# A change to a kernel

A Trainium2 kernel in Tile. Each change is traced through the code before it is run; then its result is given, and at the end why.

## The inputs

From the reference program:

~~~python
D_MODEL = 1024
BATCH = 1
SEQ = 1024
DEPTH = 2
DEC_BATCH = 8
DEC_SEQ = 1
PAST_LEN = 512
PAGE_SIZE = 128
N_MIXERS = 2
N_A_LAYERS = (DEPTH + 1) // 2
N_B_LAYERS = DEPTH // 2
CHUNK = 128
D_SGU = D_MODEL
SGU_GROUPS = 8
SGU_GROUP_DIM = D_SGU // SGU_GROUPS
N_HEADS = 8
HEAD_DIM = D_MODEL // N_HEADS
N_KV_HEADS = 2
KV_GROUP = N_HEADS // N_KV_HEADS
N_IDX_HEADS = 8
IDX_DIM = 64
TOPK_MAX = 256
Q_BLOCK = 128
Q_COLS = N_HEADS * HEAD_DIM
KV_COLS = N_KV_HEADS * HEAD_DIM
QI_COLS = N_IDX_HEADS * IDX_DIM
PROJ_B = Q_COLS + 2 * KV_COLS + QI_COLS + IDX_DIM + N_IDX_HEADS
D_FF = 2816
CONV_W = 3
ALPHA = (2 * DEPTH) ** 0.25
BETA = (8 * DEPTH) ** -0.25
LN_EPS = 1e-5
N_MOD = 6
kernel_name = 'hybrid_sgu_dsa_convglu_step'
~~~

The reference program's inputs, by name, type and shape:

~~~text
x_prompt: float32 [1, 1024, 1024]
x_sample: float32 [8, 1, 1024]
cache_k: float32 [1, 40, 128, 2, 128]
cache_v: float32 [1, 40, 128, 2, 128]
cache_kidx: float32 [1, 40, 128, 64]
state_conv: float32 [2, 8, 2, 2816]
page_table: int32 [8, 4]
c_prompt: float32 [1, 1024]
c_sample: float32 [8, 1024]
w_ada: float32 [2, 1024, 6144]
b_ada: float32 [2, 6144]
ln_g: float32 [2, 2, 1024]
ln_b: float32 [2, 2, 1024]
sgu_w_in: float32 [1, 1024, 2048]
sgu_b_in: float32 [1, 2048]
sgu_norm_g: float32 [1, 1024]
sgu_norm_b: float32 [1, 1024]
sgu_w_s: float32 [1, 8, 128, 128]
sgu_b_s: float32 [1, 8, 128]
sgu_w_out: float32 [1, 1024, 1024]
dsa_w_in: float32 [1, 1024, 2120]
dsa_w_out: float32 [1, 1024, 1024]
ffn_w_up: float32 [2, 1024, 5632]
ffn_conv_w: float32 [2, 3, 2816]
ffn_conv_b: float32 [2, 2816]
ffn_w_down: float32 [2, 2816, 1024]
~~~

## The kernel

This version passes the check below. Parts that the changes do not touch are left out, as marked.

~~~python
from collections import deque
from contextlib import ExitStack
import concourse.bass as bass
import concourse.tile as tile
from concourse import mybir
from concourse._compat import with_exitstack
F32 = mybir.dt.float32
F32R = mybir.dt.float32r
I32 = mybir.dt.int32
BF = mybir.dt.bfloat16
AF = mybir.ActivationFunctionType
OP = mybir.AluOpType
AX = mybir.AxisListType
D = 1024
KT = 8
NPT = 1024
NB = 8
T = NPT + NB
F = 2816
FT = 22
ALPHA = 4.0 ** 0.25
EPS = 1e-5
CH = [(0, 384), (384, 384), (768, 264)]
NEG = -1.0e30
BIG = 3.0e38
SCALE = 128 ** -0.5
KEEP_P = 256
KEEP_S = 128
NS = 513
SLOT = 1032
PUMP = (3, 4, 4)
PKV, PQ, PL = 7, 8, 2
PLAN = [("V1", "V", (2, 4)), ("A1", "A", (3, 5)), ("V2", "V", (7,)), ("A2", "A", (6, "s"))]
WV, WA = 2, 2
SPIN = [(1, 1), (3, 3), (2, 2), (1, 1)]
LAG = (3, 3, 3, 2, 2, 2, 2, 2)
U0 = 3
SAT = (6, 0)
QE = "GV"
KEEP = (3, 3)
# ... lines 41 to 46 stand in the diff
def hybrid_step(
    ctx: ExitStack, tc: tile.TileContext,
    x_prompt, x_sample, cache_k, cache_v, cache_kidx, state_conv, page_table, c_prompt, c_sample,
    w_ada, b_ada, ln_g, ln_b, sgu_w_in, sgu_b_in, sgu_norm_g, sgu_norm_b, sgu_w_s, sgu_b_s, sgu_w_out,
    dsa_w_in, dsa_w_out, ffn_w_up, ffn_conv_w, ffn_conv_b, ffn_w_down,
    y_prompt, y_sample, o_kp, o_vp, o_kip, o_ks, o_vs, o_kis, o_sgu, o_convp, o_convs,
):
    nc = tc.nc
    V, A, G, PE, SP = nc.vector, nc.scalar, nc.gpsimd, nc.tensor, nc.sync
    big = ctx.enter_context(tc.tile_pool(name="big", bufs=1))
    rpool = ctx.enter_context(tc.tile_pool(name="rp", bufs=1))
    tp = ctx.enter_context(tc.tile_pool(name="tp", bufs=1))
    wp = ctx.enter_context(tc.tile_pool(name="wp", bufs=4))
    raws = ctx.enter_context(tc.tile_pool(name="raws", bufs=3))
    sm = ctx.enter_context(tc.tile_pool(name="sm", bufs=1))
    dram = ctx.enter_context(tc.tile_pool(name="dram", bufs=1, space=bass.MemoryType.DRAM))
    psum = ctx.enter_context(tc.tile_pool(name="psum", bufs=4, space=bass.MemoryType.PSUM))
    BUFS = {"T": 13, "P": 2, "E": 2}
    def Tt(name, dt=F32, tag="T", n=SLOT):
# ... lines 66 to 73 stand in the diff
        mm(out, w[1], x[0], False, last)
    def mm3m(out, w, x, first, last):
        mm(out, w[0], x[0], first, False)
        mm(out, w[1], x[0], False, False)
        mm(out, w[0], x[1], False, last)
    def f(ap):
        return ap.bitcast(F32)
    def split(hi, lo, src, e_hi, e_lo):
        if e_hi == "A":
            A.activation(hi, src, AF.Copy)
        elif e_hi == "G":
            G.tensor_scalar(hi, src, 1.0, 0.0, op0=OP.mult, op1=OP.add)
        else:
            V.tensor_copy(hi, src)
        (V if e_lo == "V" else G).tensor_tensor(lo, src, f(hi), op=OP.subtract)
    def load_w(src, cols, pool=None, eng="GG"):
        n = KT * cols
        raw = raws.tile([128, SLOT], F32, name="raw", tag="raw")
        SP.dma_start(raw[:, :n].rearrange("p (k c) -> p k c", k=KT), src.rearrange("(k p) c -> p k c", p=128))
        if pool:
            hi, lo = Tt("whi", F32R, pool), Tt("wlo", F32R, pool)
        else:
            hi = wp.tile([128, SLOT], F32R, name="whi", tag="W")
            lo = wp.tile([128, SLOT], F32R, name="wlo", tag="W")
        split(hi[:, :n], lo[:, :n], raw[:, :n], eng[0], eng[1])
        return (hi[:, :n].rearrange("p (k c) -> p k c", k=KT), lo[:, :n].rearrange("p (k c) -> p k c", k=KT))
    def load_rows(src, pool=None, eng="GG"):
        raw = raws.tile([128, SLOT], F32, name="raw", tag="raw")
        SP.dma_start(raw[:, :1024], src)
        if pool:
            hi, lo = Tt("whi", F32R, pool[0]), Tt("wlo", F32R, pool[1])
        else:
            hi = wp.tile([128, SLOT], F32R, name="whi", tag="W")
            lo = wp.tile([128, SLOT], F32R, name="wlo", tag="W")
        split(hi[:, :1024], lo[:, :1024], raw[:, :1024], eng[0], eng[1])
        return hi, lo
    Hh = big.tile([128, KT, T], F32R, name="Hh")
    Hl = big.tile([128, KT, T], F32R, name="Hl")
    def load_half(src, j, eng):
        raw = raws.tile([128, SLOT], F32, name="raw", tag="raw")
        SP.dma_start(raw[:, :512].rearrange("p (k c) -> p k c", k=4),
                     src[512 * j:512 * j + 512, :].rearrange("(k p) c -> p k c", p=128))
        w = wp.tile([128, SLOT], F32R, name="wh", tag="W")
        split(w[:, 0:512], w[:, 512:1024], raw[:, :512], eng[0], eng[1])
        return [w[:, 512 * i:512 * i + 512].rearrange("p (k c) -> p k c", k=4) for i in range(2)]
    fq = deque()
    def pump(n=1):
        for _ in range(n):
            if fq:
                fq.popleft()()
    def drain():
        while fq:
            fq.popleft()()
    def dense(w, cols, c, tag="A"):
        c0, n = CH[c]
        b = bank(tag)
        for k in range(KT):
            mm3(b[:cols, :n], (w[0][:, k, :cols], w[1][:, k, :cols]), (Hh[:, k, c0:c0 + n], Hl[:, k, c0:c0 + n]),
                k == 0, k == KT - 1)
        return b
# ... lines 134 to 144 left out
    G.affine_select(out=ident, in_=ident, pattern=[[-1, 128]], compare_op=OP.is_equal, fill=0.0, base=0,
                    channel_multiplier=1)
    mhalf = sm.tile([128, 1], F32, name="mhalf")
    V.memset(mhalf, -0.5)
    def tr(out, in_):
        PE.transpose(out, in_, ident[:in_.shape[0], :in_.shape[0]])
# ... lines 151 to 168 left out
    for src in rows:
        starts.append(NPAR)
        NPAR += src.shape[0]
# ... lines 172 to 174 left out
    def load_params():
        r = 0
        for src in rows:
            n, s = src.shape[0], 0
            while s < n:
                m = min(n - s, 128 - r % 128)
                i = r // 128
                A.dma_start(PROW[r % 128:r % 128 + m, i * 128:(i + 1) * 128], src[s:s + m, :])
# ... lines 183 to 190 left out
    def ada_round(L, r, mk):
        st = {}
        def step(k):
            if k == 0:
                st["b"] = bank("B")
            rw = [mk(), mk()]
            for half in range(2):
                SP.dma_start(rw[half][:, :1024],
                             w_ada[L, k * 128:(k + 1) * 128, 2048 * r + 1024 * half:2048 * r + 1024 * half + 1024])
            for g in range(4):
                PE.matmul(st["b"][32 * g:32 * g + 32, :512], SCT[:, k, :], rw[g // 2][:, (g % 2) * 512:(g % 2 + 1) * 512],
                          start=(k == 0), stop=(k == KT - 1), skip_group_check=True)
        def fin():
            S = mk()
            A.activation(S[:, :512], st["b"], AF.Copy)
            b2 = bank("B")
            for j in range(4):
                tr(b2[:, j * 128:(j + 1) * 128], S[:, j * 128:(j + 1) * 128])
            bb = PAR[:, pBADA + L * 48 + 16 * r:pBADA + L * 48 + 16 * r + 16].rearrange("p (g j) -> p g j", j=4)
            mo = MOD[L][:, 16 * r:16 * r + 16, :].rearrange("p (g j) c -> p g j c", j=4)
            src = b2.rearrange("p (j g c) -> p g j c", j=4, g=4)
            for g in range(4):
                V.tensor_tensor(mo[:, g], src[:, g, :, 0:9], bb[:, g].unsqueeze(2).to_broadcast([128, 4, 9]), op=OP.add)
        out = [lambda k=k: step(k) for k in range(KT)]
        out.append(fin)
        return out
    def rawmk():
        return raws.tile([128, SLOT], F32, name="raw", tag="raw")
# ... lines 219 to 222 left out
    def fetch_x(c):
        for j in blocks_of(c):
            XT[j] = rawmk() if c == 0 else Tt("xt")
# ... lines 226 to 236 left out
    def half_load(k, hh):
        w = Tt("adaw", tag="P" if k in (2, 5) else "T")
# ... lines 239 to 241 left out
    def half_step(k, w, b):
        for g in range(4):
            PE.matmul(b[32 * g:32 * g + 32, :256], SCT[:, k, :], w[:, 256 * g:256 * g + 256], start=(k == 0), stop=(k == KT - 1),
                      skip_group_check=True)
    def half_end(hh, b):
        S = Tt("adas")
        A.activation(S[:, :256], b[:, :256], AF.Copy)
        b2 = bank("B")
        for j in range(2):
            tr(b2[:, j * 128:(j + 1) * 128], S[:, j * 128:(j + 1) * 128])
        bb = PAR[:, pBADA:pBADA + 16].rearrange("p (s h g j) -> p h j s g", s=2, h=2, g=2)[:, hh]
        mo = MOD[0][:, 0:16, :].rearrange("p (s h g j) c -> p h j s g c", s=2, h=2, g=2)[:, hh]
        src = b2[:, :256].rearrange("p (j s g c) -> p j s g c", j=2, s=2, g=2)
        for j in range(2):
            for i in range(2):
                V.tensor_tensor(mo[:, j, i], src[:, j, i, :, 0:9], bb[:, j, i].unsqueeze(2).to_broadcast([128, 2, 9]), op=OP.add)
# ... lines 258 to 299 left out
    def apply(c, k, b, af, R, lo="G"):
# ... lines 301 to 303 left out
        ht = sm.tile([128, 384], F32, name="ht", tag="ht", bufs=2)
# ... lines 305 to 310 left out
        (V if lo == "V" else G).tensor_tensor(Hl[:, k, c0:c0 + n], ht[:, :n], f(Hh[:, k, c0:c0 + n]), op=OP.subtract)
# ... lines 312 to 323 left out
    def norm_block(src, j, nt, tag="B"):
        n = ntok(j)
        bb = [bank(tag), bank(tag)]
        for k in range(KT):
            tr(bb[k // 4][:n, (k % 4) * 128:(k % 4 + 1) * 128], src(k))
# ... lines 329 to 334 left out
    def ln_steps(R, c, af, after=None, tag="B", tags="EP"):
        st = {}
        def t1(j):
            st[j] = rawmk() if j % 3 == 2 else Tt("n", tag=tags[j % 3])
# ... lines 339 to 345 left out
        if after:
            out.append(after)
# ... lines 348 to 360 left out
    aw.append([half_load(k, 1) for k in range(KT)])
# ... lines 362 to 382 left out
    def sgu_consts():
        ws = Tt("ws")
        SP.dma_start(ws[:, :1024].rearrange("p (g s) -> p g s", g=8), sgu_w_s[0].rearrange("g t s -> t g s"))
        G.affine_select(out=ws[:, :1024].rearrange("p (g s) -> p g s", g=8), in_=ws[:, :1024].rearrange("p (g s) -> p g s", g=8),
                        pattern=[[0, 8], [-1, 128]], compare_op=OP.is_ge, fill=0.0, base=0, channel_multiplier=1)
        for i in range(2):
            b = bank("B")
            for g in range(4):
                tr(b[:, g * 128:(g + 1) * 128], ws[:, (4 * i + g) * 128:(4 * i + g + 1) * 128])
# ... lines 392 to 406 left out
    PSC = [sm.tile([128, FT, NB], F32, name=f"PSC{l}") for l in range(2)]
    def conv_state(l):
        srow = Tt("srow")
        src = state_conv[l].rearrange("b j (f p) -> (b j f) p", p=128)
        SP.dma_start(srow[:, :256].rearrange("p (a c) -> p a c", c=128), src[0:256, :].rearrange("(a p) c -> p a c", p=128))
        SP.dma_start(srow[:96, 256:384], src[256:352, :])
# ... lines 413 to 419 left out
        def cw(j):
            return PAR[:, pCW + (l * 3 + j) * FT:pCW + (l * 3 + j + 1) * FT].unsqueeze(2).to_broadcast([128, FT, NB])
# ... lines 422 to 424 left out
        V.tensor_tensor(PSC[l], PSC[l], t2, op=OP.add)
        V.tensor_tensor(PSC[l], PSC[l], PAR[:, pCB + l * FT:pCB + (l + 1) * FT].unsqueeze(2).to_broadcast([128, FT, NB]),
# ... lines 427 to 463 left out
    fq.extend(ada_round(0, 1, lambda: Tt("adaw", tag="P")))
# ... lines 465 to 487 left out
    def vmix(j):
        if j == 8:
            g0, g1 = rawmk(), rawmk()
# ... lines 491 to 495 left out
        mix(j, NT[j])
    for j in range(9):
        if j < 8:
            fq.append(lambda j=j: vnorm(j) if j == 0 else None)
        fq.append(lambda j=j: (vnorm(j + 1) if j < 8 else None, vmix(j)))
    U = {}
    def product(m, c):
        c0, n = CH[c]
        V.tensor_tensor(VT[m][:, c0:c0 + n], VT[m][:, c0:c0 + n], U[m][:, c0:c0 + n], op=OP.mult)
    for i in range(8, 16):
        m = i - 8
        U[m] = Tt("U", tag="PPTT"[m % 4])
        for c in range(3):
            b = dense(pieces[i], 128, c)
            c0, n = CH[c]
            A.activation(U[m][:, c0:c0 + n], b[:, :n], AF.Gelu_apprx_tanh, bias=PAR[:, pSBI + m:pSBI + 1 + m])
            pump(2 if i < 12 else 1)
            if i > 11:
                product(m, c)
            if i == 15:
                for k in range(8):
                    split(Hh[:, k, c0:c0 + n], Hl[:, k, c0:c0 + n], VT[k][:, c0:c0 + n], "A", "V")
        if i == 11:
            drain()
            for c in range(3):
                for k in range(4):
                    product(k, c)
            fq.extend(ada_round(0, 2, rawmk))
        zload(i + 2)
    drain()
    for i in range(18, 24):
        zload(i)
    gate = gates(0, 2, "g02")
    t64 = {}
    def accumulate(R, dt, c, b, gate):
        gp, gs = gate
        c0, n = CH[c]
        npr = min(n, NPT - c0)
        V.scalar_tensor_tensor(R[c][:, dt, :npr], b[:, :npr], gp[:, dt:dt + 1], R[c][:, dt, :npr], op0=OP.mult, op1=OP.add)
        if n > npr:
            if dt == 0:
                t64[0] = sm.tile([128, KT, NB], F32, name="t64", tag="t64")
            V.tensor_tensor(t64[0][:, dt, :], b[:, npr:n], gs[:, dt, :], op=OP.mult)
            if dt == KT - 1:
                V.tensor_tensor(R[c][:, :, npr:n], R[c][:, :, npr:n], t64[0], op=OP.add)
    def out_proj(pcs, R, gate, af):
        for c in range(3):
            for dt in range(8):
                b = dense(pcs[dt], 128, c)
                accumulate(R, dt, c, b, gate)
                pump(2)
            fq.extend(ln_steps(R, c, af))
    af = affine(0, 3, 0)
    out_proj([pieces[16 + d] for d in range(8)], R, gate, af)
    def conv_glu(l, R, gate, tail_af, last, slow, prefetch=None):
        up = ffn_w_up[l]
        keep = KEEP[l]
        seven = l in SEVEN
        def last_t(ff):
            return ff < FT - 1 or keep == 3
        def row_tags(ff):
            if not seven:
                return "TT" if last_t(ff) else None
            return "TT" if ff < 2 else ("PE" if ff == 2 else ("PT" if ff < FT - 2 else None))
        wl = {}
        def wload(ff, s):
            if ff >= FT:
                return
            if s < 2:
                wl[ff, s] = load_w(up[:, s * F + ff * 128:s * F + (ff + 1) * 128], 128, pool="T" if ff == 1 else None)
            else:
                wl[ff, s] = load_rows(ffn_w_down[l, ff * 128:(ff + 1) * 128, :], pool=row_tags(ff), eng="AG" if seven and ff >= S0 else "GG")
        alast = sm.tile([128, 10, FT], F32, name="alast", tag="x2")
        gg = {}
        dq = deque()
        def down(grp, c, dt):
            c0, n = CH[c]
            b = bank("B")
            for i, ff in enumerate(grp):
                w = wl[ff, 2]
                mm3(b[:, :n], [x[:, dt * 128:(dt + 1) * 128] for x in w], [x[:, c0:c0 + n] for x in gg[ff]],
                    i == 0, i == len(grp) - 1)
            accumulate(R, dt, c, b, gate)
        def dpump(n):
            for _ in range(n):
                if dq:
                    dq.popleft()()
        tick = [0]
        def background():
            pump(2)
            tick[0] += 1
            if slow and not fq and tick[0] % 4 == 0:
                slow.popleft()()
        class Tile:
            pass
        tiles = {}
        def parts(ff):
            t = tiles[ff] = Tile()
            As, Cc = Tt("As", tag="E"), Tt("Cc", tag="P")
            gh, gl = Tt("gh", F32R), Tt("gl", F32R, "T" if last_t(ff) else "P")
            gg[ff] = (gh, gl)
            w0, w1, w2 = (PAR[:, pCW + (l * 3 + j) * FT + ff:pCW + (l * 3 + j) * FT + ff + 1] for j in range(3))
            cb = PAR[:, pCB + l * FT + ff:pCB + l * FT + ff + 1]
            def gate_part(c):
                c0, n = CH[c]
                npr = min(n, NPT - c0)
                b = dense(wl[ff, 0], 128, c)
                A.activation(As[:, c0:c0 + n], b[:, :n], AF.Copy)
                A.activation(Cc[:, c0:c0 + npr], b[:, :npr], AF.Identity, scale=w2, bias=cb)
                if n > npr:
                    V.scalar_tensor_tensor(Cc[:, NPT:T], b[:, npr:n], w2, PSC[l][:, ff, :], op0=OP.mult, op1=OP.add)
                for d, w in ((1, w1), (2, w0)):
                    a0 = max(c0, d)
                    V.scalar_tensor_tensor(Cc[:, a0:c0 + npr], As[:, a0 - d:c0 + npr - d], w, Cc[:, a0:c0 + npr],
                                           op0=OP.mult, op1=OP.add)
                A.activation(Cc[:, c0:c0 + n], Cc[:, c0:c0 + n], AF.Gelu_apprx_tanh)
            def up_part(c):
                c0, n = CH[c]
                b = dense(wl[ff, 1], 128, c)
                V.tensor_tensor(Cc[:, c0:c0 + n], b[:, :n], Cc[:, c0:c0 + n], op=OP.mult)
                split(gh[:, c0:c0 + n], gl[:, c0:c0 + n], Cc[:, c0:c0 + n], "A", "V")
            def finish():
                A.activation(alast[:, :, ff], As[:, 1022:1032], AF.Copy)
                if ff < FT - keep:
                    dq.extend(lambda c=c, dt=dt, ff=ff: down([ff], c, dt) for c in range(3) for dt in range(8))
            t.a, t.u, t.finish = gate_part, up_part, finish
        FB = {}
        def form(i, part, k):
            if (k, part) not in FB:
                FB[k, part] = Tt(f"F{k}{part}", F32R)
            return FB[k, part][:, i * TH:(i + 1) * TH]
        def form_steps():
            def X(i, j, k):
                return [f(x[:, 4 * i + k, j * TH:(j + 1) * TH]) for x in (Hh, Hl)]
            st = {}
            def sums(k):
                x11, x12, x21, x22 = (X(i, j, k) for i in range(2) for j in range(2))
                st[k] = rawmk()
                t1, t2, t4 = (st[k][:, i * TH:(i + 1) * TH] for i in range(3))
                V.tensor_tensor(t1, x12[0], x11[0], op=OP.subtract)
                V.tensor_tensor(t1, t1, x12[1], op=OP.add)
                V.tensor_tensor(t1, t1, x11[1], op=OP.subtract)
                V.tensor_tensor(t2, x22[0], t1, op=OP.subtract)
                V.tensor_tensor(t2, t2, x22[1], op=OP.add)
                G.tensor_tensor(t4, x21[0], t2, op=OP.subtract)
                G.tensor_tensor(t4, t4, x21[1], op=OP.add)
            def parts_of(k):
                form(0, 0, k), form(0, 1, k)
                split(FB[k, 0], FB[k, 1], st[k], "A", "V")
            def third(k):
                x12, x22 = X(0, 1, k), X(1, 1, k)
                d = sm.tile([128, 384], F32, name="d", tag="ht", bufs=2)[:, :TH]
                V.tensor_tensor(d, x22[0], x12[0], op=OP.subtract)
                V.tensor_tensor(d, d, x22[1], op=OP.add)
                V.tensor_tensor(d, d, x12[1], op=OP.subtract)
                split(Hh[:, k, TH:2 * TH], Hl[:, k, TH:2 * TH], d, "A", "V")
            return deque([lambda k=k, g=g: g(k) for k in range(4) for g in (sums, parts_of)] + [lambda k=k: third(k) for k in range(4)])
        raw_w, ops = {}, {}
        def wraw(ff, s):
            if ff < FT:
                t = raws.tile([128, SLOT], F32, name="raw", tag="raw")
# ... lines 657 to 694 stand in the diff
            u2 = sm.tile([128, 384], F32, name="u2", tag="ht", bufs=2)[:, :TH]
            w0, w1, w2 = (PAR[:, pCW + (l * 3 + j) * FT + ff:pCW + (l * 3 + j) * FT + ff + 1] for j in range(3))
            cb = PAR[:, pCB + l * FT + ff:pCB + l * FT + ff + 1]
            a, u, r = slice(0, TH), slice(TH, 2 * TH), slice(2 * TH, T)
            nr = NPT - 2 * TH
            def x(i, j):
                return [[H[:, 4 * i + k, j * TH:(j + 1) * TH] for k in range(4)] for H in (Hh, Hl)]
            def t(i):
                return [[form(i, part, k) for k in range(4)] for part in range(2)]
            def W(name):
                return ops[ff, name]
            def conv(c0, n, src, at):
                for d, w in ((1, w1), (2, w0)):
                    o = max(0, d - at)
                    V.scalar_tensor_tensor(Cc[:, c0 + o:c0 + n], src[:, at + o - d:at + n - d], w, Cc[:, c0 + o:c0 + n],
                                           op0=OP.mult, op1=OP.add)
# ... lines 711 to 755 stand in the diff
            conv(TH, TH, As, 2)
            gelu(u)
            V.scalar_tensor_tensor(Cc[:, 2 * TH:2 * TH + 1], As[:, TH + 1:TH + 2], w1, Cc[:, 2 * TH:2 * TH + 1], op0=OP.mult, op1=OP.add)
# ... lines 759 to 782 stand in the diff
            wload(*s)
        seq = [(ff, p) for ff in range(2) for p in ("a0", "a1", "u0", "u1")] + [(ff, p) for ff in range(2) for p in ("a2", "u2")] \
            + [(ff, p) for ff in range(2, S0 if seven else FT) for p in ("a0", "a1", "a2", "u0", "u1", "u2")]
        forms = form_steps() if seven else deque()
        for ff, p in seq:
            if ff not in tiles:
                parts(ff)
            if (ff, p) == (0, "a2"):
                drain()
            getattr(tiles[ff], p[0])(int(p[1]))
            dpump(4)
            background()
            if ff > 1 and forms:
                if len(forms) > 4 or (ff, p[0]) == (S0 - 1, "u") and p != "u0":
                    forms.popleft()()
                    if len(forms) < 4:
                        forms.popleft()()
            n = ff + 2 if ff == 0 else ff + 1
            if p == "a2" and ff != 1:
                if seven and n >= S0:
                    wraw(n, 0)
                else:
                    wload(n, 0)
            if p == "u2":
                if ff != 1:
                    if seven and n >= S0:
                        wraw(n, 1)
                    else:
                        wload(n, 1)
                if not seven or ff + 1 < S0:
# ... lines 813 to 822 stand in the diff
            slow.popleft()()
        if prefetch:
            prefetch()
        for c in range(3):
            for dt in range(8):
                down(list(range(FT - keep, FT)), c, dt)
                pump(2)
            if tail_af:
                fq.extend(ln_steps(R, c, tail_af, (lambda c=c: last(c)) if last else None, "A", "TT" if seven else "EE"))
            else:
                last(c)
        al = alast.rearrange("p t f -> p (t f)")
        b = bank("B")
        tr(b[:110, 0:128], al[:, 0:110])
        tr(b[:110, 128:256], al[:, 110:220])
        ao = Tt("ao")
        V.tensor_copy(ao[:110, :256], b[:110, :256])
        SP.dma_start(o_convp[l, 0].rearrange("j (f p) -> (j f) p", p=128), ao[0:44, 0:128])
        for s in range(NB):
            t = s + 2
            SP.dma_start(o_convs[l, s, 1].rearrange("(f p) -> f p", p=128),
                         ao[(t % 5) * 22:(t % 5) * 22 + 22, (t // 5) * 128:(t // 5 + 1) * 128])
    gate = gates(0, 5, "g05")
    slow = deque(x for r in range(3) for x in ada_round(1, r, rawmk))
    xsp = [dram.tile([128, KT, CH[c][1]], F32, name=f"xsp{c}") for c in range(3)]
    af_box = {}
    spilled = []
    def spill(c):
        SP.dma_start(xsp[c], R[c])
        spilled.append(c)
    class Lazy:
        def __iter__(self):
            if "v" not in af_box:
                af_box["v"] = affine(1, 0, 1)
            return iter(af_box["v"])
    dwin = dsa_w_in[0]
    dcols = [(2048, 72)] + [(1536 + 128 * i, 128) for i in range(4)] + [(1024 + 128 * i, 128) for i in range(4)] \
        + [(128 * i, 128) for i in range(8)]
    pcs = {}
    def dload(i):
        if i < len(dcols):
            o, n = dcols[i]
            pcs[i] = load_w(dwin[:, o:o + n], n, [None, None, "T", "T", "P"][i] if i < 5 else None, eng=QE if i >= 9 else "GG")
    conv_glu(0, R, gate, Lazy(), spill, slow, lambda: (dload(0), dload(1)))
    misc = Tt("misc")
    at = [0]
    def carve(n, p=128):
        v = misc[:p, at[0]:at[0] + n]
        at[0] += n
        return v
    cmin, m01, bits, pows = carve(128), carve(256), carve(31).bitcast(I32), carve(31)
    onec, rmask, rep, ET, PN = carve(1), carve(8), carve(128, 8), carve(128, 8), carve(128, 8)
    WI, OS8, WM = carve(64), carve(64), carve(8)
    QSI = sm.tile([64, 8, 32], F32, name="QSI", tag="x1")
    WI = WI.rearrange("p (b c) -> p b c", b=8)
    OS8 = OS8.rearrange("p (b c) -> p b c", b=8)
    V.memset(cmin, BIG)
    G.affine_select(out=cmin, in_=cmin, pattern=[[-1, 128]], compare_op=OP.is_ge, fill=-BIG, base=0, channel_multiplier=1)
    V.memset(m01[:, 0:128], 0.0)
    V.tensor_scalar(m01[:, 128:256], cmin, 0.0, NEG, op0=OP.is_lt, op1=OP.mult)
# ... lines 883 to 888 left out
    G.affine_select(out=rv, in_=rv, pattern=[[-32, 4], [-8, 2]], compare_op=OP.is_ge, fill=0.0, base=0, channel_multiplier=1)
    G.affine_select(out=rv, in_=rv, pattern=[[32, 4], [8, 2]], compare_op=OP.is_ge, fill=0.0, base=7, channel_multiplier=-1)
# ... lines 891 to 894 left out
        G.affine_select(out=rr[:, :, e, :], in_=rr[:, :, e, :], pattern=[[0, 4], [1, 8]], compare_op=OP.is_equal, fill=0.0, base=0,
                        channel_multiplier=-1)
# ... lines 897 to 899 left out
    junk = Tt("junk", BF, n=2 * SLOT)
# ... lines 901 to 907 left out
    V.tensor_scalar(pidx, pidx, 32.0, iop, op0=OP.mult, op1=OP.add)
# ... lines 909 to 911 left out
    def gather(dst, src, s):
        G.indirect_dma_start(out=dst, out_offset=None, in_=src,
# ... lines 914 to 916 left out
    def ki_part(c):
# ... lines 918 to 922 left out
        V.tensor_tensor(KIl[0:64, c0:c0 + npr], b[0:64, :npr], f(KIh[0:64, c0:c0 + npr]), op=OP.subtract)
# ... lines 924 to 927 left out
    def ki_rows(c):
        jj = [j for j in blocks_of(c) if j < 8]
        m = len(jj)
        KWt = rawmk()[:, :m * 72].rearrange("p (a c) -> p a c", c=72)
# ... lines 932 to 937 left out
        if c == 2:
# ... lines 939 to 941 left out
            kis = rawmk()[:8, :64]
# ... lines 943 to 947 left out
    def qi_part(t, c):
# ... lines 949 to 954 left out
        V.tensor_tensor(QI[c][64:128, h0, :npr], b[0:64, :npr], f(QI[c][0:64, h0, :npr]), op=OP.subtract)
        V.tensor_tensor(QI[c][0:64, h1, :npr], b[64:128, :npr], f(QI[c][64:128, h1, :npr]), op=OP.subtract)
# ... lines 957 to 961 left out
    def S(b):
        if b not in Spk:
            Spk[b] = Tt(f"S{b}"), 0
# ... lines 965 to 970 left out
    def idx_steps(b):
        def step(h, s, n):
            p = bank("A" if b < 6 else "B")
            q = QI[b // 3][:, h, (b % 3) * 128:(b % 3 + 1) * 128]
            mm(p[:, :n], q, KIh[:, s:s + n], True, False)
            mm(p[:, :n], q, KIl[:, s:s + n], False, True)
            rl = raws.tile([128, SLOT], F32, name="raw", tag="raw")
            A.activation(rl[:, :n], p[:, :n], AF.Relu, scale=0.125)
            if h == 0:
                V.tensor_scalar(S(b)[:, s:s + n], rl[:, :n], WI[:, b, h:h + 1], None, op0=OP.mult)
            else:
                V.scalar_tensor_tensor(S(b)[:, s:s + n], rl[:, :n], WI[:, b, h:h + 1], S(b)[:, s:s + n], op0=OP.mult, op1=OP.add)
        def diag():
            V.tensor_tensor(S(b)[:, b * 128:], S(b)[:, b * 128:], cmin, op=OP.min)
        return [lambda h=h, s=s, n=n: step(h, s, n) for h in range(8) for s, n in segs(128 * (b + 1))] + [diag]
    def search(name, items, eng):
# ... lines 987 to 992 left out
        if eng == "V":
            def counts(c):
                for i, (_, x, n, W, K) in enumerate(items):
                    V.tensor_scalar(junkV[:n, :W], x, c if c == 0.0 else f(c[:n, i:i + 1]), 0.0, op0=OP.is_ge, op1=OP.add,
# ... lines 997 to 1019 left out
        else:
            def counts(c, scale):
                for i, (_, x, n, W, K) in enumerate(items):
                    A.activation(junkA[:n, :W], x, AF.Sign, bias=c if c == 0.0 else f(c[:n, i:i + 1]),
# ... lines 1024 to 1028 left out
            G.tensor_tensor(acc, cnt, lim, op=OP.subtract)
# ... lines 1030 to 1037 left out
            for i in range(30, -1, -1):
# ... lines 1039 to 1041 left out
                G.tensor_tensor(acc, cnt, lim, op=OP.subtract)
# ... lines 1043 to 1045 left out
        for i, (key, x, n, W, K) in enumerate(items):
# ... lines 1047 to 1049 left out
            lock.append(1)
            cum = Tt("cum", tag="E")
            if eng == "A":
                yield V.tensor_scalar(cum[:n, :W], x, f(ti), 0.0, op0=OP.is_gt, op1=OP.add, accum_out=ci)
                V.tensor_scalar(bi, ci, K - 0.5, si, op0=OP.is_ge, op1=OP.mult)
                V.tensor_tensor(ti, ti, bi, op=OP.add)
            yield V.tensor_scalar(cum[:n, :W], x, f(ti), 0.0, op0=OP.is_gt, op1=OP.add, accum_out=ci)
            V.tensor_scalar(ai, ci, -1.0, float(K), op0=OP.mult, op1=OP.add)
            eq = Tt("eq", tag="E")
            yield V.tensor_scalar(eq[:n, :W], x, f(ti), None, op0=OP.is_equal)
            yield V.tensor_tensor_scan(cum[:n, :W], onec[:n].to_broadcast([n, W]), eq[:n, :W], 0.0, op0=OP.mult, op1=OP.add)
            yield V.scalar_tensor_tensor(eq[:n, :W], cum[:n, :W], ai, eq[:n, :W], op0=OP.is_gt, op1=OP.mult)
            yield V.scalar_tensor_tensor(x, x, f(ti), eq[:n, :W], op0=OP.is_lt, op1=OP.add)
# ... lines 1063 to 1076 left out
    def sample_scores():
# ... lines 1078 to 1082 left out
        def pair(ss):
# ... lines 1084 to 1093 left out
            for i, s in enumerate(ss):
                r0, e = 32 * (s // 2), s % 2
                PE.matmul(st["p"][r0:r0 + 32, :512], QSI[:, s, :], kt[0:64, i * 512:(i + 1) * 512], start=(e == 0), stop=(e == 1),
                          skip_group_check=True)
        def end():
            SS = Spk[3][0][:, 512:1026]
            rl = rawmk()
            A.activation(rl[:, :512], st["p"], AF.Relu, scale=0.125)
            pn = bank("B")
            for s in range(NB):
                r0, e = 32 * (s // 2), s % 2
                PE.matmul(pn[r0:r0 + 32, :8], QSI[:, s, :], kiT, start=(e == 0), stop=(e == 1), skip_group_check=True)
# ... lines 1106 to 1120 left out
    def starts(key):
        ready.add(key)
        for name, eng, keys in PLAN:
            if key in keys and ready.issuperset(keys):
                items = [(k, S(k), 128, 128 * (k + 1), KEEP_P) if k != "s" else (k, Spk[3][0][:8, 512:512 + NS], 8, NS, KEEP_S)
                         for k in keys]
                sq[eng].append(search(name, items, eng))
    for i in range(2, 5):
        dload(i)
    for c in range(3):
# ... lines 1131 to 1141 left out
        fq.append(lambda c=c: ki_rows(c))
        for b in blocks_of(c):
            if 2 <= b < 8:
                fq.extend(idx_steps(b))
                fq.append(lambda b=b: starts(b))
# ... lines 1147 to 1150 left out
    ksr, vsr = rawmk()[:8, :256], sm.tile([8, 256], F32, name="vsr", tag="x2")
    def kv_rows(kf, keep, srow, o_p, o_s):
        dst = []
        def go(i):
            if i % 2 == 0:
                dst.append(Tt("KO", tag="E") if keep is None else Tt("VO"))
                if keep is not None:
                    keep.append(dst[-1])
# ... lines 1159 to 1173 left out
    for w in range(2):
        kf = [Tt("kf0", tag="P"), Tt("kf1", tag="P")]
        for kvh in range(2):
            i = 5 + 2 * w + kvh
            if w == 0:
                kh, kl = Tt("kh", F32R), Tt("kl", F32R)
                KTs.append((kh, kl))
            for c in range(3):
# ... lines 1182 to 1184 left out
                if w == 0:
                    G.tensor_scalar(kh[:, c0:c0 + n], kf[kvh][:, c0:c0 + n], 1.0, 0.0, op0=OP.mult, op1=OP.add)
                    G.tensor_tensor(kl[:, c0:c0 + n], kf[kvh][:, c0:c0 + n], f(kh[:, c0:c0 + n]), op=OP.subtract)
# ... lines 1188 to 1212 left out
    def start_units(src, chunks, out, depth):
        seq = [(i, j) for i in range(8) for j in range(2)]
        wt, bk = {}, {}
        def load(n):
            if n < 16:
                i, j = seq[n]
                wt[n] = load_half(src[:, i * 128:(i + 1) * 128], j, QE)
# ... lines 1220 to 1233 left out
    def mask(b):
        return m01[:, 128:256] if b == 0 else (m01 if b == 1 else S(b))
    def qk_head(b, h):
        W = 128 * (b + 1)
        if h == 0:
            qh, ql = Tt("qh", F32R, "P"), Tt("ql", F32R, "P")
            qv = [x[:, :1024].rearrange("p (h t) -> p h t", h=8) for x in (qh, ql)]
            split(qv[0], qv[1], Q[b // 3][:, :, (b % 3) * 128:(b % 3 + 1) * 128], "G", "G")
# ... lines 1242 to 1244 left out
        if W <= 384 and h % 4 < 2:
            L = sm.tile([128, 384], F32, name="L", tag="ht", bufs=2)
        else:
            L = wp.tile([128, SLOT], F32, name="L", tag="W")
        Lt[b, h] = L
        mx = sm.tile([128, 4], F32, name="mx", tag="mx", bufs=8)
        sg = segs(W)
# ... lines 1252 to 1256 left out
        A.activation(L[:, :W], L[:, :W], AF.Exp, bias=mx[:, len(sg) - 1:len(sg)], scale=-1.0, accum_out=mx[:, 3:4])
        V.reciprocal(mx[:, 3:4], mx[:, 3:4])
        G.tensor_scalar(L[:, :W], L[:, :W], mx[:, 3:4], 0.0, op0=OP.mult, op1=OP.add)
    def pv_head(b, h):
# ... lines 1261 to 1264 left out
        for k0 in range(0, b + 1, 4):
# ... lines 1266 to 1269 left out
            ph = rawmk()
# ... lines 1271 to 1275 left out
        if i == 3:
# ... lines 1277 to 1279 left out
            V.tensor_tensor(dl, ov, f(dh), op=OP.subtract)
    def sample_attention():
# ... lines 1282 to 1303 left out
        def scores(ss):
            if "p" not in st:
                st["p"] = bank("A")
            for v in range(2):
                for s in ss:
                    r0, first = 32 * (s // 2), s % 2 == 0 and v == 0
                    PE.matmul(st["p"][r0:r0 + 32, :512], qsa[:, s, v, :], st["kt", s][:, v * 512:(v + 1) * 512], start=first, stop=False,
                              skip_group_check=True)
        def softmax():
# ... lines 1313 to 1315 left out
            for s in range(NB):
                for v in range(2):
                    r0, e = 32 * (s // 2), s % 2
                    PE.matmul(pn[r0:r0 + 32, :8], qsa[:, s, v, :], knT[:, v, :], start=(e == 0 and v == 0), stop=(e == 1 and v == 1),
                              skip_group_check=True)
            for j in range(4):
                PE.matmul(p[32 * j:32 * j + 32, :512], ET[:, 32 * j:32 * j + 32], SS[:8, :512], start=False, stop=True,
                          skip_group_check=True)
# ... lines 1324 to 1334 left out
        def transposed():
# ... lines 1336 to 1338 left out
            st["PT"] = KT2[0]
            A.activation(st["PT"][:, :512], b, AF.Copy)
# ... lines 1341 to 1344 left out
        def values(ss):
# ... lines 1346 to 1354 left out
            for r in range(4):
                for s in ss:
                    PE.matmul(od(s), st["PT"][:, r * 128 + 32 * (s // 2):r * 128 + 32 * (s // 2) + 32], kc[s][:, r * 256:(r + 1) * 256],
                              start=(r == 0), stop=False, skip_group_check=True)
            for s in ss:
                PE.matmul(od(s), PN[:, 32 * (s // 2):32 * (s // 2) + 32], vsr, start=False, stop=True, skip_group_check=True)
        def end():
# ... lines 1362 to 1366 left out
            for i in range(4):
                bh, v = divmod(i, 2)
                for e in range(2):
                    src = b[:, i * 128:(i + 1) * 128].rearrange("p (j r) -> p j r", j=4)[:, e::2, 8 * e + 4 * v:8 * e + 4 * v + 4]
                    V.tensor_copy(OS8[:, 4 * v:4 * v + 4, 4 * bh + e:4 * bh + e + 3:2], src.rearrange("p j g -> p g j"))
            split(Hh[:, :, NPT:T], Hl[:, :, NPT:T], OS8, "A", "V")
# ... lines 1373 to 1384 left out
    def start_out(c):
        start_units(dwo, (c,), lambda dt, c, b: accumulate(R1, dt, c, b, gate12), 1)
        units.append(lambda: fq.extend(ln_steps(R1, c, af13, tags="EE")))
    heads = [(b, h) for b in range(8) for h in range(8)]
    late = deque()
    for i, (b, h) in enumerate(heads):
# ... lines 1391 to 1399 left out
        late.append((b, h))
# ... lines 1401 to 1428 left out
    def final(c):
        if c == 0:
            for i, src in enumerate((ln_g, ln_b)):
                gbt[i] = raws.tile([128, SLOT], F32, name="raw", tag="raw")
                SP.dma_start(gbt[i][:, :D], bass.AP(tensor=src.tensor, offset=src.offset + 3 * D, ap=[[0, 128], [1, D]]))
# ... lines 1434 to 1445 left out
        for j in blocks_of(c):
            fq.append(lambda j=j: go(j))
# ... lines 1448 to 1454 left out
def kernel(**inputs):
# ... lines 1456 to 1461 left out
    for name in _INS:
        a = _np.ascontiguousarray(inputs[name])
        arrays[f"in_{name}_dram"] = a
        args.append(nc.dram_tensor(f"in_{name}_dram", a.shape, mybir.dt.from_np(a.dtype), kind="ExternalInput").ap())
    for i, shape in enumerate(_OUTS):
        args.append(nc.dram_tensor(f"out_{i}_dram", shape, F32, kind="ExternalOutput").ap())
# ... lines 1468 to 1471 left out
~~~

## The check

Each version is built for the chip and then run in the instruction-level simulator with its race detector on. The run must end, and the outputs must be finite and agree with the reference within bounds. A version can fail by a data race, a semaphore race, a deadlock, NaN or inf, wrong values, a read of memory that it has not written, or a refusal by the build. The simulator fills memory that was never written with NaN and refuses most reads of bytes that still belong to an earlier tile. Tile gives a tile its slot at its first write; tiles of one tag take their slots in the order in which the code first writes them, while other ready work may be reordered; a deadlock over slots is found when the kernel is built.

## Change 1, to the kernel above

~~~diff
--- before.py
+++ after.py
@@ -41,6 +41,7 @@
 SEVEN = (1,)
 TH = 344
 S0 = 4
+DP = (0, 2, 2, 2, 3, 3, 3, 3, 3, 3, 0)
 HY = 640
 TB = (1, 4, 7)
 @with_exitstack
@@ -66,8 +67,12 @@
         return tp.tile([128, n], dt, name=name, tag=tag, bufs=BUFS[tag])
     def bank(tag="A"):
         return psum.tile([128, 512], F32, name="ps" + tag, tag="ps" + tag)
+    pin = [False]
+    def pinned(i):
+        if pin[0]:
+            tc.keep_in_program_order(i)
     def mm(out, l, r, start, stop):
-        PE.matmul(out, l, r, start=start, stop=stop)
+        pinned(PE.matmul(out, l, r, start=start, stop=stop))
     def mm3(out, w, x, first, last):
         mm(out, w[0], x[0], first, False)
         mm(out, w[0], x[1], False, False)
@@ -657,38 +662,34 @@
                 SP.dma_start(t[:, :1024].rearrange("p (k c) -> p k c", k=KT),
                              up[:, s * F + ff * 128:s * F + (ff + 1) * 128].rearrange("(k p) c -> p k c", p=128))
                 raw_w[ff, s] = [t[:, 0:512], t[:, 512:1024]]
-        def operand(ff, g):
+        def sums(ff, g):
             if ff >= FT:
                 return
             (a11, a12), (a21, a22) = raw_w[ff, 0], raw_w[ff, 1]
-            def slot(name):
-                t = wp.tile([128, SLOT], F32R, name="ws", tag="W")
-                hi, lo = t[:, 0:512], t[:, 512:1024]
-                ops[ff, name] = [x.rearrange("p (k c) -> p k c", k=4) for x in (hi, lo)]
-                return hi, lo
-            todo = []
-            if g in (0, 2, 4, 5):
-                name, src = {0: ("A11", a11), 2: ("A12", a12), 4: ("A21", a21), 5: ("A22", a22)}[g]
-                todo.append((*slot(name), src))
+            sf = Tt("sf", tag="P") if ff > S0 else rawmk()
+            x, y = sf[:, 0:512], sf[:, 512:1024]
+            if g == 1:
+                G.tensor_tensor(x, a21, a22, op=OP.add)
+                G.tensor_tensor(y, x, a11, op=OP.subtract)
             else:
-                sf = Tt("sf", tag="P") if ff > S0 else rawmk()
-                x, y = sf[:, 0:512], sf[:, 512:1024]
-                if g == 1:
-                    G.tensor_tensor(x, a21, a22, op=OP.add)
-                    G.tensor_tensor(y, x, a11, op=OP.subtract)
-                else:
-                    G.tensor_tensor(x, a11, a21, op=OP.subtract)
-                    G.tensor_tensor(y, a12, a22, op=OP.subtract)
-                    G.tensor_tensor(y, y, x, op=OP.add)
-                todo += [(*slot(f"S{g}"), x), (*slot(f"S{g + 1}"), y)]
-            for hi, lo, src in todo:
-                split(hi, lo, src, "A", "G")
+                G.tensor_tensor(x, a11, a21, op=OP.subtract)
+                G.tensor_tensor(y, a12, a22, op=OP.subtract)
+                G.tensor_tensor(y, y, x, op=OP.add)
+            raw_w[ff, f"S{g}"], raw_w[ff, f"S{g + 1}"] = x, y
+        def operand(ff, name):
+            if ff >= FT:
+                return
+            src = raw_w[ff, int(name[1]) - 1][int(name[2]) - 1] if name[0] == "A" else raw_w[ff, name]
+            t = wp.tile([128, SLOT], F32R, name="ws", tag="W")
+            hi, lo = t[:, 0:512], t[:, 512:1024]
+            ops[ff, name] = [x.rearrange("p (k c) -> p k c", k=4) for x in (hi, lo)]
+            split(hi, lo, src, "A", "G")
         def half_product(b, w, xs, first, last=True):
             for k in range(4):
                 x = [x[k] for x in xs]
                 for n, (i, j) in enumerate(((0, 0), (0, 1), (1, 0))):
-                    PE.matmul(b[:, :TH], w[i][:, k, :], x[j], start=first and k == 0 and n == 0, stop=last and k == 3 and n == 2,
-                              skip_group_check=True)
+                    pinned(PE.matmul(b[:, :TH], w[i][:, k, :], x[j], start=first and k == 0 and n == 0, stop=last and k == 3 and n == 2,
+                                     skip_group_check=True))
         def seven_tile(ff):
             Cc, X = Tt("Cc", tag="E"), Tt("X", tag="E")
             As, p5 = X[:, 0:TH + 2], X[:, TH + 2:2 * TH + 2]
@@ -711,45 +712,49 @@
             def gelu(s):
                 A.activation(Cc[:, s], Cc[:, s], AF.Gelu_apprx_tanh)
             def ends(s):
-                split(gg[ff][0][:, s], gg[ff][1][:, s], Cc[:, s], "A", "G")
+                split(gg[ff][0][:, s], gg[ff][1][:, s], Cc[:, s], "A", "V")
             def step(n):
-                dpump((0, 4, 4, 4, 4, 4, 4, 0)[n - 1])
+                dpump(n)
                 background()
             ba = bank("A")
             half_product(ba, W("A11"), x(0, 0), True)
             A.activation(u2, ba[:, :TH], AF.Copy)
+            step(DP[0])
             be = bank("A")
             half_product(be, W("A11"), x(0, 2), True)
-            step(1)
+            step(DP[1])
+            operand(ff, "S3")
             bb = bank("A")
             half_product(bb, W("S1"), t(0), True)
             A.activation(p5, bb[:, :TH], AF.Copy)
-            step(2)
-            operand(ff, 3)
+            step(DP[2])
+            operand(ff, "S4")
+            wraw(ff + 1, 0)
             bd = bank("A")
             half_product(bd, W("S2"), t(1), True)
             V.tensor_tensor(u2, bd[:, :TH], u2, op=OP.add)
-            step(3)
-            wraw(ff + 1, 0)
-            operand(ff, 4)
+            step(DP[3])
+            operand(ff, "A21")
             half_product(ba, W("A12"), x(1, 0), False)
             A.activation(Cc[:, a], ba[:, :TH], AF.Identity, scale=w2, bias=cb)
             V.tensor_copy(As[:, 0:2], ba[:, TH - 2:TH])
             conv(0, TH, ba, 0)
             gelu(a)
+            step(DP[4])
             half_product(be, W("A12"), x(1, 2), False)
             A.activation(Cc[:, 2 * TH:NPT], be[:, :nr], AF.Identity, scale=w2, bias=cb)
             V.scalar_tensor_tensor(Cc[:, NPT:T], be[:, nr:TH], w2, PSC[l][:, ff, :], op0=OP.mult, op1=OP.add)
             conv(2 * TH, nr, be, 0)
             A.activation(alast[:, :, ff], be[:, nr - 2:TH], AF.Copy)
-            step(4)
-            operand(ff, 5)
+            step(DP[5])
+            operand(ff, "A22")
             wraw(ff + 1, 1)
             bc = bank("A")
             half_product(bc, W("S3"), [[H[:, k, u] for k in range(4)] for H in (Hh, Hl)], True)
             V.tensor_tensor(p5, bc[:, :TH], p5, op=OP.add)
-            step(5)
-            operand(ff + 1, 0)
+            step(DP[6])
+            operand(ff + 1, "A11")
+            sums(ff + 1, 1)
             half_product(bb, W("S4"), x(1, 1), False)
             V.tensor_tensor(As[:, 2:TH + 2], bb[:, :TH], u2, op=OP.add)
             A.activation(Cc[:, u], As[:, 2:TH + 2], AF.Identity, scale=w2, bias=cb)
@@ -759,24 +764,27 @@
             V.scalar_tensor_tensor(Cc[:, 2 * TH:2 * TH + 2], As[:, TH:TH + 2], w0, Cc[:, 2 * TH:2 * TH + 2], op0=OP.mult, op1=OP.add)
             gelu(r)
             G.tensor_tensor(p5, p5, u2, op=OP.add)
-            step(6)
-            wload(ff, 2)
+            step(DP[7])
+            operand(ff + 1, "S1")
             bg = bank("A")
             half_product(bg, W("A21"), x(0, 2), True)
-            step(7)
-            operand(ff + 1, 1)
+            step(DP[8])
+            operand(ff + 1, "S2")
             half_product(bc, W("A22"), t(2), False)
             V.tensor_tensor(u2, bc[:, :TH], u2, op=OP.add)
-            half_product(bg, W("A22"), x(1, 2), False)
             gg[ff] = (Tt("gh", F32R), Tt("gl", F32R))
             V.tensor_tensor(Cc[:, u], p5, Cc[:, u], op=OP.mult)
             ends(u)
             V.tensor_tensor(Cc[:, a], u2, Cc[:, a], op=OP.mult)
             ends(a)
+            step(DP[9])
+            wload(ff, 2)
+            half_product(bg, W("A22"), x(1, 2), False)
             V.tensor_tensor(Cc[:, r], bg[:, :TH], Cc[:, r], op=OP.mult)
             ends(r)
-            step(8)
-            operand(ff + 1, 2)
+            step(DP[10])
+            operand(ff + 1, "A12")
+            sums(ff + 1, 3)
             if ff < FT - keep:
                 dq.extend(lambda c=c, dt=dt, ff=ff: down([ff], c, dt) for c in range(3) for dt in range(8))
         for s in ((0, 0), (0, 1), (1, 0), (1, 1), (0, 2)):
@@ -813,10 +821,16 @@
                     wload(ff + 1, 2)
                 tiles[ff].finish()
         if seven:
-            for i in range(3):
-                operand(S0, i)
+            operand(S0, "A11")
+            sums(S0, 1)
+            operand(S0, "S1")
+            operand(S0, "S2")
+            operand(S0, "A12")
+            sums(S0, 3)
+            pin[0] = True
             for ff in range(S0, FT):
                 seven_tile(ff)
+            pin[0] = False
         dpump(100)
         drain()
         while slow:
~~~

### Trace

1. The hunks, in order.
   - `DP` is added: eleven pump counts.
   - `pin`, `pinned` and `tc.keep_in_program_order` wrap the matmuls in `mm` and `half_product`.
   - The old `operand(ff, g)` splits into `sums(ff, g)` (tile `sf`, tag "P", or raw for ff = 4) and `operand(ff, name)` (one "W" slot).
   - `seven_tile`: operands, `wraw`, `wload(ff, 2)` and steps move; the last `bg` product moves behind the `gh`/`gl` writes; the `lo` part in `ends` goes from G to V.
   - The prologue lists the first four operands singly and sets `pin` around the loop.

2. Names. "A21" gives `raw_w[ff, 1][0]` = a21 and "A12" gives `raw_w[ff, 0][1]` = a12. "S1".."S4" are stored by `sums` under the same keys. Each `sums` stands before its operands: in the prologue `sums(S0, 1)` precedes S1 and S2, and `sums(S0, 3)` precedes S3 in tile 4. S4 is still y = a12 − a22 + x. For ff = 22 both functions return at once. `DP` has indices 0 to 10, each used once; the sum is 0+2+2+2+18+0 = 24, exactly the 24 `down` calls that one tile queues.

3. "W" (4 slots), tile 4. The prologue fills A11, S1, S2, A12. S3 needs A11's slot; A11's readers, `ba` and `be`, are already issued. S4 takes S1's slot after `bb`, A21 takes S2's after `bd`, and A22 takes A12's after the second `be` product. Then A11(5) follows S3 (`bc` done), S1(5) follows S4 (`bb` done), S2(5) follows A21 (`bg` first half), and A12(5) follows A22, at the end after the last `bg` product. Every reuse follows the last reader in code order; tiles 5 to 19 repeat this.

4. Tiles 20 and 21: `row_tags` gives None for ff ≥ 20, so the rows go into "W". First-write order is A11(21), S1(21), S2(21), whi(20), wlo(20), A12(21), S3(21) and so on. Can this lock? whi(20) needs A22(20)'s slot, whose last reader `half_product(bg, W("A22"), x(1, 2), False)` stands after the `wload`. That product needs neither whi nor wlo, so PE reaches it. wlo(20) then waits for A11(21), freed by `ba` and `be` of tile 21, which also need nothing later. With whi and wlo(20) held to the end, two slots rotate: A12 after S1 (`bb`), S3 after S2 (`bd`), S4 after A12 (`be`), A21 after S3 (`bc`), A22 after S4 (`bb` second), whi(21) after A21, wlo(21) after A22. The pinned PE order is ba, be, bb, bd, ba, be, bc, bb, bg, bc, bg, and each product's operand depends only on earlier ones. No cycle. The old order also needed a delayed operand here: S2(21) after `be`(21).

5. "P" (2 slots). New order: sf1(ff+1), whi(ff), sf3(ff+1). At the start of tile 5 whi(4) and sf3(5) are held. sf1(6) takes sf3(5)'s place after the S3 and S4 splits. whi(5) takes whi(4)'s, free once the 24 downs are issued by `step(DP[9])`, or sf1(6)'s after the S2 split. sf3(6) takes the remaining one. At tile 20 whi(19) stays held, since 19 is not below FT − 3; sf1(21) and sf3(21) share the other slot in turn, the latter after S2(21)'s split, which needs only `bg` A21(20). Tile 4 uses raw for both sums, and sf1(5) takes the slot of a finished `Cc`. This closes.

6. "T" (13 slots). The eight `FB` tiles stay. With gh, gl, wlo of the previous tile that is 11; gh and gl make 13. wlo(ff) must then wait for a previous tile's slot; `wload(ff, 2)` stands right after `step(DP[9])`, where the last downs of ff − 1 are issued. At 19 the downs of 18 are finished the same way. At 20 the rows are in "W", so gh and gl make 13. At 21 gh needs a form tile, freed by `half_product(bc, W("A22"), t(2), False)`, which comes before gh. Any further "T" residents are in lines left out, but the previous order reached the same demand.

7. "raw" (3 slots). Prologue: w(4,0), w(4,1), sf1, sf3; sf3 waits for the S1 and S2 splits, which need W slots from tile 3's finished weights. In tile 4 `wraw(5, 0)` takes w(4,0), whose last readers, A12 and `sums(4, 3)`, are already written. `wraw(5, 1)` and the rows load follow sf3 and w(4,1), read last by A22. In tile 20 the rows' raw is held until wlo(20) is written, during tile 21; w(21,0) and w(21,1) already have their slots, and only rows(21) comes after. Progress remains.

8. bc takes bd's bank after the `u2` add, or ba's; bg takes one of the remaining freed ones. bg lives across bc's last product: at that point bc and bg are live, and the next tile's ba and be find two banks. bd of the next tile may need bg's, freed by the `Cc[:, r]` multiply, which waits on nothing later. Does `start` clear another group? The Trainium skill's PSUM page says `first_mm` clears its bank and quadrants; each product here has its own bank, and the second half uses `start=False` onto set bits, as intended. Downs use psB.

9. "E": X and Cc. X is first written by p5, then Cc by the first Identity. X(ff+1) waits for X(ff) or Cc(ff), and the half products read neither: they can wait on them through bank release. p5, u2 and As keep their arithmetic order: bc is read into p5 before its second product, then into u2.

10. `ends` on V subtracts two SBUF inputs that both start at partition 0, with a write to SBUF. The Trainium skill's VectorE page ties the hang to inputs starting in different quadrants, so it does not arise. f32r output is what the old G subtract wrote.

11. Pinning. A down of ff − 1, now pinned at `DP[1]` of tile ff, needs whi and wlo(ff−1). These need earlier downs, the S2 split or gh's write, all resting on earlier PE work. So program order on PE cannot close a ring. Transposes through `tr` are not pinned. What `tc.keep_in_program_order` does inside the builder is not printed; that is the remaining uncertainty.

12. Weighing. No fault was found on the printed lines. The riskiest new access is the "W" sharing at tiles 20 and 21, closed by the `bg` and `be` products that depend on neither whi(20) nor wlo(20). The next risk is the pinned order meeting a full tag; step 11 closes it. The forecast is that the version will build, end and agree with the reference.

Verdict before the run: it passes the check (chance of passing: 80 in 100).

### Result

The version deadlocked.

~~~text
DeadlockException: Deadlock detected!
Tile d_19137 (needed by I-19138, InstTensorTensor from kernel.py::653) is waiting for a slot of tag 'ht' of pool 'sm' (bufs=2); all of that tag's slots are held by d_19077, d_19083.
Tile Cc_18803 (needed by I-18832, InstActivation from kernel.py::609) is waiting for a slot of tag 'P' of pool 'tp' (bufs=2); all of that tag's slots are held by whi_18433, whi_18797.
Tile psA_19029 (needed by I-19030, InstMatmult from kernel.py::75) is waiting for a slot of tag 'psA' (without tag= or offset=, a tile's tag is its name) of pool 'psum' (bufs=4); all of that tag's slots are held by psA_18806, psA_18864, psA_18918, psA_18976.
Tile raw_19167 (needed by I-19168, InstTensorTensor from kernel.py::675) is waiting for a slot of tag 'raw' (without tag= or offset=, a tile's tag is its name) of pool 'raws' (bufs=3); all of that tag's slots are held by raw_18974, raw_19149, raw_19155.
Tile ws_19161 (needed by I-19162, InstActivation from kernel.py::88) is waiting for a slot of tag 'W' of pool 'wp' (bufs=4); all of that tag's slots are held by whi_18791, wlo_18792, ws_19152, ws_19158.
If the tiles on a line above must be live at the same time, raise bufs= for their tag or give some of them another tag.
  line 1482, in kernel: with _tile.TileContext(nc, schedule_with_timeline_sim=True) as tc:
~~~

## Trying a fix

`Cc_18803`, tile 3's `Cc`, waits for "P", held by whi_18433 and whi_18797, the rows of tiles 2 and 3. Their downs lag. After tile 0, `dq` holds 24; tile 1's last two parts take 8 and `finish` adds 24, giving 40. Tiles 2 and 3 each take 24 and add 24, so tile 4 starts with 16 downs of tile 2 and 24 of tile 3. `pin[0] = True` puts those 16 behind `ba` and `be` of tile 4, whose operands and banks need tile 3 finished: psA_18806 and its fellows wait for `Cc`. That closes the ring; the "ht", "raw" and "W" lines follow from it. The 24 in `DP` does not clear the lag while each tile adds 24. A repair must issue exactly those 16 before pinning, which also makes every later tile finish its predecessor's downs.

~~~diff
--- before.py
+++ after.py
@@ -828,4 +828,5 @@
             operand(S0, "A12")
             sums(S0, 3)
+            dpump(16)
             pin[0] = True
             for ff in range(S0, FT):
~~~

The 16 downs need tile 2's rows, `gh`, `gl` and "psB" banks, so they can run unpinned and free "P" for `Cc`, and "E" for tile 4. Then `dq` holds 24 at each pinned tile and `step(DP[9])` empties it before `wload(ff, 2)`. "P" and "T" then close by count, and the order of additions into `R` is unchanged. The remaining risk is a second ring in the pinned tail or in left-out residents. Chance of passing: 83 in 100.

The patched version passed the check.

The run confirms that 16 downs issued before the pin are enough for the check; the patched version was not run on a chip. The patch cures the fault and keeps every part of the change, pinning included. One reading is too wide: "whose operands and banks need tile 3 finished". `ba` and `be` use only A11, which already has a slot, ws_19152; only their banks wait. "A repair must issue exactly those 16" is too strict: for this ring it is enough that those 16 get out from behind tile 4's pinned products, however that is done. "`dq` holds 24 at each pinned tile" holds for tiles 4 to 19; tiles 20 and 21 start with an empty `dq`, since tiles 19 to 21 queue no downs.

## Why change 1 failed

The rule comes from the message: a tile that gets no slot stops the build. Pinning adds a second rule: whatever must release that slot may not stand behind an instruction that the waiting tile holds up.

The passing kernel has the same backlog of 16 downs; its matmuls were not pinned, so ready downs could issue ahead of tile 4's products and release tile 2's rows.

On a chip. The build stops while the instructions are being ordered, so no program exists and nothing reaches a chip.

The trace in hindsight. Step 11 is the error: "A down of ff − 1, now pinned at `DP[1]` of tile ff". It assumed that the queue at the handoff held only the 24 downs of the tile just finished. Step 2 counted "exactly the 24 `down` calls that one tile queues" but never what `dq` already held. Running `seq` by hand for tiles 0 to 3, with `dpump(4)` and `tiles[ff].finish()`, gives the 16 left over. Step 8 counted banks only among the pinned tiles, not tile 3's. Step 5's "sf1(5) takes the slot of a finished `Cc`" and step 7's "tile 3's finished weights" took it for granted that tile 3 finishes, and step 12's "step 11 closes it" rests on the same error.

Steps 5 and 6 share the error: in the failing version, by `step(DP[9])` of tile ff, the 24 pumps are 16 downs of ff − 2 and 8 of ff − 1. So whi(3) would survive to `step(DP[7])` of tile 5, while sf3(5), which needs its slot, feeds `operand(ff, "S3")` before that. No run showed this second ring by itself. The patched version starts at 24, which removes it too.

The trace named no second fault.

To carry over. When matmuls that were free to move are pinned to code order, count what the deferred queue already holds at the first pinned one, and check whether any pinned instruction ahead of those items waits, directly or through other tiles, for a slot that only they release.
